# A change to a kernel

A Trainium2 kernel in raw Bass. Each change is traced through the code before it is run; then its result is given, and at the end why.

## The inputs

From the reference program:

~~~python
D_MODEL = 1024
BATCH = 1
SEQ = 2048
DEPTH = 2
DEC_BATCH = 8
DEC_SEQ = 1
PAST_LEN = 2048
PAGE_SIZE = 128
N_HEADS = 16
HEAD_DIM = 64
N_KV_HEADS = 4
Q_PER_KV = N_HEADS // N_KV_HEADS
IDX_HEADS = 8
IDX_DIM = 64
IDX_SCALE = (IDX_HEADS * IDX_DIM) ** -0.5
TOPK_MAX = 256
ROPE_THETA = 500000.0
ROPE_FRACTION = 4
Q_BLOCK = 128
ATTN_SIZES = (N_HEADS * HEAD_DIM, N_KV_HEADS * HEAD_DIM, N_KV_HEADS * HEAD_DIM,
              IDX_HEADS * IDX_DIM, IDX_DIM, IDX_HEADS)
ATTN_PROJ = sum(ATTN_SIZES)
ATTN_SPLITS = tuple(int(s) for s in np.cumsum(ATTN_SIZES)[:-1])
D_RNN = D_MODEL
RG_BLOCKS = 8
RG_BLOCK_W = D_RNN // RG_BLOCKS
CONV_W = 4
RG_C = 8.0
N_GROUPS = 4
EXPERTS_PER_GROUP = 8
N_EXPERTS = N_GROUPS * EXPERTS_PER_GROUP
TOPK_IN_GROUP = 2
D_EXPERT = 256
MOE_BLOCK = 128
N_ATTN = (DEPTH + 1) // 2
N_REC = DEPTH // 2
EPS = 1e-6
kernel_name = 'dsa_rglru_hier_moe_adaln_step'
~~~

The reference program's inputs, by name, type and shape:

~~~text
x_prompt: float32 [1, 2048, 1024]
x_sample: float32 [8, 1, 1024]
cache_k: float32 [1, 160, 128, 4, 64]
cache_v: float32 [1, 160, 128, 4, 64]
cache_kidx: float32 [1, 160, 128, 64]
state_h: float32 [1, 8, 1024]
state_conv: float32 [1, 8, 3, 1024]
page_table: int32 [8, 16]
c_prompt: float32 [1, 1024]
c_sample: float32 [8, 1024]
ada_w: float32 [2, 1024, 6144]
ada_b: float32 [2, 6144]
norm_mix_g: float32 [2, 1024]
norm_ffn_g: float32 [2, 1024]
norm_final_g: float32 [1024]
attn_w_in: float32 [1, 1024, 2120]
attn_w_out: float32 [1, 1024, 1024]
rec_w_in: float32 [1, 1024, 2048]
rec_conv_w: float32 [1, 4, 1024]
rec_conv_b: float32 [1, 1024]
rec_w_a: float32 [1, 8, 128, 128]
rec_b_a: float32 [1, 1024]
rec_w_x: float32 [1, 8, 128, 128]
rec_b_x: float32 [1, 1024]
rec_lambda: float32 [1, 1024]
rec_w_out: float32 [1, 1024, 1024]
moe_w_group: float32 [2, 1024, 4]
moe_b_group: float32 [2, 4]
moe_w_expert: float32 [2, 1024, 32]
moe_b_expert: float32 [2, 32]
moe_w1: float32 [2, 32, 1024, 512]
moe_w2: float32 [2, 32, 256, 1024]
~~~

## The kernel

This version passes the check below. Parts that the changes do not touch are left out, as marked.

~~~python
import itertools
import math
from contextlib import ExitStack
import concourse.bass as bass
import numpy as np
from concourse import mybir
F32 = mybir.dt.float32
BF16 = mybir.dt.bfloat16
I32 = mybir.dt.int32
ALU = mybir.AluOpType
ACT = mybir.ActivationFunctionType
AX = mybir.AxisListType
# ... lines 13 to 15 left out
SEQ = 2048
NT = SEQ // P
# ... lines 18 to 21 left out
H, DH, NKV = 16, 64, 4
GQ = H // NKV
# ... lines 24 to 62 left out
        self.eng, self.sem, self.base, self.n = eng, sem, 0, 0
# ... lines 64 to 69 left out
        self.base, self.n = self.outer + i * per, 0
    def leave(self, turns):
        assert self.n == self.per, (self.n, self.per)
        self.base, self.n = self.outer + turns * self.per, 0
# ... lines 74 to 89 left out
def phase_modulation(nc, T):
    with ExitStack() as ctx, Semaphores(nc, T["whole_run"]) as sems:
# ... lines 92 to 95 left out
        R = 1 + NS
# ... lines 97 to 102 left out
        slab = [pair[:, 0], pair[:, 1], T["KT"][:, :, :].rearrange("p n s -> p (n s)").rearrange("p (k c) -> p k c", k=KC), slab3[:, :, :]]
        res = sb("res", [R, 2, 512])
        ident = T["ident"]
# ... lines 106 to 112 left out
        ident_done = sem("ident")
# ... lines 114 to 185 left out
def norm_modulate(dve, link, h, x, rs, gain, shift):
    link(dve.scalar_tensor_tensor(h, x, rs, gain, ALU.mult, ALU.mult))
    return dve.tensor_tensor(h, h, shift, ALU.add)
def load_modulation(eng, T, l, chunk, prompt_tile, sample_tile, sem):
    for half in range(2):
        cols = slice(half * 512, half * 512 + 512)
        eng.dma_start(prompt_tile[:, cols], T["mods"][l, chunk * 2 + half, 0:1, :].broadcast_to([P, 512])).then_inc(sem, 16)
        eng.dma_start(sample_tile[0:NS, cols], T["mods"][l, chunk * 2 + half, 1:1 + NS, :]).then_inc(sem, 16)
NPRE = 10
EARLY = list(range(2, NPRE))
def phase_project(nc, T):
    CH = [(0, 512), (512, 1024), (1024, 1536), (1536, 2048), (2048, C_END)]
    NCH, BANKS = len(CH), 3
    SEGS = 2 * NCH
    CUTS = {m: -(-(m + 1) * P // 512) for m in EARLY}
    L = {m: (m + 1) * P for m in EARLY}
    PIECES = {m: IH * CUTS[m] for m in EARLY}
    WIDE = NPRE * P
    def by_act(m):
        return m % 2 == 1
    def order(m):
        return EARLY.index(m)
    def before(m):
# ... lines 209 to 219 stand in the diff
        s, of = s - first, last - first
        return range(n * s // of, n * (s + 1) // of)
    def pairs_at(m, g):
# ... lines 223 to 230 stand in the diff
        return 2 * j + half, slice(512 * c, min(512 * c + 512, L[m])), (k - 1 if half else k - 2 * CUTS[m] + 1)
    with ExitStack() as ctx, Semaphores(nc, T["whole_run"], ("out_done0", "out_done1")) as sems:
        def sb(name, shape, dt=F32):
            return ctx.enter_context(nc.sbuf_tensor("project_" + name, shape, dt))
        def sem(name):
            return sems("project_" + name)
        w, w_in = T["project_w"], T["project_w_in"]
        gain = sb("gain", [P, D])
        shift = sb("shift", [P, D])
        x = sb("x", [P, 2, D])
        h = sb("h", [P, 2, D])
        hT = sb("hT", [P, 2, KC, P])
        proj = sb("proj", [P, 2, C_END])
        rope = sb("rope", [P, NT + 1, 2 * ROT])
        rot = sb("rot", [P, 29, ROT])
        ss = sb("ss", [P, 2])
        rs = sb("rs", [P, 2])
        qi_rows = sb("qi_rows", [P, 520])
        wi = sb("wi", [P, IH])
        qiT = sb("qiT", [P, IH // 2, P])
        relu = sb("relu", [P, 2, 512])
        score = sb("score", [P, 3, WIDE])
        causal = sb("causal", [P, P])
# ... lines 254 to 260 left out
        ident, KT, kiT, V1 = T["ident"], T["KT"], T["kiT"], T["V1"]
# ... lines 262 to 272 left out
        (consts, qi_in, scaled, qi_turned, qiT_ready, dotted, relud, summed, asked, balanced, hidden, hide_out) = (sem(n) for n in (
            "consts", "qi_in", "scaled", "qi_turned", "qiT_ready", "dotted", "relud", "summed", "asked", "balanced", "hidden", "hide_out"))
# ... lines 275 to 279 left out
            if rows == P:
                return T[name + "_prompt"][t * P:(t + 1) * P]
            return T[name + "_sample"][0:NS]
        with nc.Block() as block:
            @block.sync
            def _(sp):
                def modulation(chunk, tile_, row, rows, s):
                    for half in range(2):
                        cols = slice(half * 512, half * 512 + 512)
                        part = T["mods"][0, chunk * 2 + half, row:row + rows, :]
                        sp.dma_start(tile_[:, cols], part.broadcast_to([P, 512]) if rows == 1 else part).then_inc(s, 16)
                def load(t, b, rows):
                    wait(sp, x_used, t - 1)
                    sp.dma_start(x[0:rows, b], rows_at("x", t, rows)).then_inc(x_in[b], 16)
                modulation(1, gain, 0, 1, mod_in)
                modulation(0, shift, 0, 1, mod_in)
                sp.dma_start(h[:, 0, :], T["norm_mix_g"][0:1, :].broadcast_to([P, D])).then_inc(mod_in, 16)
                load(*tiles[0])
                sp.dma_start(rope[:, 0:NT], T["rope"][0:SEQ].rearrange("(t p) r -> p t r", p=P)).then_inc(mod_in, 16)
                sp.dma_start(rope[0:NS, NT], T["rope"][SEQ:SEQ + NS]).then_inc(mod_in, 16)
                load(*tiles[1])
                for m in range(2):
                    sp.wait_ge(consts, 4)
                    sp.dma_start(T["hides"][m, :, 0:(m + 1) * P], hide[:, (1 - m) * P:2 * P]).then_inc(hide_out, 16)
# ... lines 304 to 310 stand in the diff
                        sp.dma_start(qi_rows[:, :], T["qs"][m * P:(m + 1) * P, D:D + 520]).then_inc(qi_in, 16)
                    if t == NT - 2:
                        sp.wait_ge(x_used, NT)
                        modulation(1, gain[0:NS, :], 1, NS, mod_s_in)
                        modulation(0, shift[0:NS, :], 1, NS, mod_s_in)
                        sp.dma_start(x[0:NS, 1, :], T["norm_mix_g"][0:1, :].broadcast_to([NS, D])).then_inc(mod_s_in, 16)
                    for m in EARLY:
                        if SEGS * t < search_span(m)[1] <= SEGS * (t + 1):
                            sp.wait_ge(hidden, order(m) + 1)
                            sp.dma_start(T["hides"][m, :, 0:L[m]], hide[:, 0:L[m]]).then_inc(hide_out, 16)
                sp.wait_ge(hide_out, 16 * NPRE)
            @block.gpsimd
            def _(pool):
                pool.memset(V1[:, :, :, DH:P], 1.0).then_inc(v_copied, 1)
                pool.memset(causal[:, :], 0.0).then_inc(consts, 1)
                pool.wait_ge(consts, 1)
                pool.affine_select(out=causal[:, :], in_=causal[:, :], compare_op=ALU.is_ge, fill=MASKED,
                                   base=0, pattern=[[-1, P]], channel_multiplier=1).then_inc(consts, 1)
                def link(_):
                    pool.drain()
                def start(t, b, rows):
                    pool.wait_ge(squared, t + 1)
                    norm_rstd(pool, link, rs[0:rows, b:b + 1], ss[0:rows, b:b + 1],
# ... lines 334 to 355 left out
            def _(act):
# ... lines 357 to 361 left out
                def keep_turned(t, b, rows):
                    act.wait_ge(h_turned, t + 1)
                    act.wait_ge(squared, t + 1)
                    act.activation(hT[:, b, :, 0:rows], psT[:, :, 0:rows], ACT.Copy).then_inc(hT_ready, 1)
                def keep_keys(t):
                    act.wait_ge(k_turned, t + 1)
                    act.activation(KT[:, :, t * P:(t + 1) * P], psK[:, 0:2, :], ACT.Copy).then_inc(kT_copied, 1)
                    for half in range(2):
                        act.activation(kiT[half * DH:(half + 1) * DH, t * P:(t + 1) * P], psK[0:DH, 2, :],
                                       ACT.Copy).then_inc(kT_copied, 1)
                def keep_projected(t, b, rows, c):
# ... lines 373 to 376 left out
                        act.wait_ge(k_turned, t - 1)
                        act.wait_ge(v_copied, t)
                    act.activation(proj[0:rows, b, c0:c1], pj[0:rows, (t * NCH + c) % BANKS, 0:c1 - c0], ACT.Copy).then_inc(evac, 1)
                def take_index_queries(m):
                    act.wait_ge(qi_turned, order(m) + 1)
                    act.activation(qiT[:, :, :], aux[:, 0, :].rearrange("p (k q) -> p k q", q=P), ACT.Copy).then_inc(qiT_ready, 1)
                def rectify(m, pair):
                    for k in (2 * pair, 2 * pair + 1):
                        n = before(m) + k
                        h_, keys, earlier = piece(m, k)
                        act.wait_ge(dotted, n + 1)
                        wait(act, summed, n - 1)
                        act.activation(relu[:, k % 2, 0:keys.stop - keys.start], aux[:, k % 2, 0:keys.stop - keys.start], ACT.Relu).then_inc(relud, 1)
                def weigh(m, r):
                    act.wait_ge(asked, asked_before(m) + r + 1)
                    act.activation(passed[:, 1, 0:L[m]], score[:, order(m) % 3, 0:L[m]], ACT.Sign, bias=cand[:, 1:2].bitcast(F32),
                                   accum_out=balance[:, :]).then_inc(balanced, 1)
                start(*tiles[0])
                keep_turned(*tiles[0])
                for t, b, rows in tiles:
                    if t < NT:
                        start(*tiles[t + 1])
                    for s in range(SEGS):
# ... lines 400 to 408 stand in the diff
                            keep_turned(*tiles[t + 1])
                        for m in EARLY:
                            for pair in pairs_at(m, t * SEGS + s):
                                rectify(m, pair)
                        for m in EARLY:
                            for r in rounds_at(m, t * SEGS + s):
                                if by_act(m) and r < 31:
                                    weigh(m, r)
            @block.vector
            def _(dve):
                def link(_):
                    dve.drain()
                def normed(t, b, rows):
                    dve.wait_ge(rstd_done, t + 1)
                    wait(dve, h_turned, t - 1)
                    if rows == P:
                        norm_modulate(dve, link, h[:, b], x[:, b], rs[:, b:b + 1], gain[:, :], shift[:, :]).then_inc(x_used, 1)
                    else:
                        dve.wait_ge(mod_s_in, 16 * 5)
                        link(dve.scalar_tensor_tensor(h[0:rows, b], x[0:rows, b], rs[0:rows, b:b + 1], gain[0:rows, :], ALU.mult, ALU.mult))
                        link(dve.tensor_tensor(h[0:rows, b], h[0:rows, b], x[0:rows, 1 - b], ALU.mult))
                        dve.tensor_tensor(h[0:rows, b], h[0:rows, b], shift[0:rows, :], ALU.add).then_inc(x_used, 1)
                def turn_heads(t, b, rows):
                    dve.wait_ge(evac, t * NCH + NCH)
                    for c0, nh, r0 in ((0, H + NKV, 0), (C_QI, IH + 1, H + NKV)):
# ... lines 434 to 446 left out
                def scale_weights(m):
                    dve.wait_ge(qi_in, 16 * (order(m) + 1))
                    dve.tensor_scalar(wi[:, :], qi_rows[:, 512:520], IDX_SCALE, None, ALU.mult).then_inc(scaled, 1)
                    dve.drain()
                def add_up(m, pair):
                    n0, buf = before(m), order(m) % 3
# ... lines 453 to 464 left out
                def search(m, r):
                    v = int(by_act(m))
                    at, out, marks = score[:, order(m) % 3, 0:L[m]], hide[:, 0:L[m]], passed[:, v, 0:L[m]]
# ... lines 468 to 476 left out
                    if r == 0:
# ... lines 478 to 480 left out
                        if by_act(m):
# ... lines 482 to 484 left out
                    elif r < 32 and by_act(m):
# ... lines 486 to 494 left out
                    elif r == 32 and by_act(m):
# ... lines 496 to 511 left out
                        dve.tensor_tensor(oth, oth, stp, ALU.bitwise_and)
                        dve.drain()
                        dve.tensor_tensor(cnd, cnd, oth, ALU.bitwise_xor)
                    elif r == 33:
                        dve.wait_ge(hide_out, 16 * (2 + order(m)))
                        counted(threshold, ALU.is_gt)
                        dve.tensor_scalar(out, at, threshold, None, ALU.is_equal)
                        dve.tensor_scalar(cnt, cnt, -float(TOPK), None, ALU.add)
                    elif r == 34:
                        dve.drain()
                        dve.tensor_tensor_scan(marks, out, out, cnt, ALU.add, ALU.bypass)
                    elif r == 35:
                        dve.drain()
                        dve.scalar_tensor_tensor(out, marks, 0.0, out, ALU.is_gt, ALU.mult)
                    elif r == 36:
                        dve.drain()
                        dve.scalar_tensor_tensor(out, at, threshold, out, ALU.is_lt, ALU.add)
                        dve.drain()
                        dve.tensor_scalar(out, out, -BIG, None, ALU.mult).then_inc(hidden, 1)
                dve.wait_ge(mod_in, 16 * 7)
                link(dve.tensor_tensor(gain[:, :], gain[:, :], h[:, 0], ALU.mult))
                normed(*tiles[0])
                dve.wait_ge(consts, 2)
                dve.memset(hide[:, 0:P], 0.0).then_inc(consts, 1)
# ... lines 536 to 553 stand in the diff
                turn_heads(*tiles[NT])
            @block.tensor
            def _(pe):
                pe.wait_ge(w_in, 16 * KC)
                def turn(t, b, rows):
                    pe.wait_ge(x_used, t + 1)
                    wait(pe, hT_ready, t)
                    pe.sem_inc(spare, 1)
                    for k in range(KC):
                        last = pe.transpose(psT[:, k, 0:rows], h[0:rows, b, k * P:(k + 1) * P], ident[0:rows, 0:rows])
                    last.then_inc(h_turned, 1)
                def turn_keys(t, b):
                    pe.wait_ge(roped, t + 1)
                    wait(pe, kT_copied, 3 * t)
                    for n in range(NKV // 2):
                        pe.transpose(psK[:, n, :], proj[:, b, C_K + n * P:C_K + (n + 1) * P], ident[:, :])
                    pe.transpose(psK[0:DH, 2, :], proj[:, b, C_KI:C_WI], ident[:, :]).then_inc(k_turned, 1)
                def turn_index_queries(m):
                    pe.wait_ge(qi_in, 16 * (order(m) + 1))
                    wait(pe, relud, before(m))
                    for k in range(IH // 2):
                        last = pe.transpose(aux[:, 0, k * P:(k + 1) * P], qi_rows[:, k * P:(k + 1) * P], ident[:, :])
                    last.then_inc(qi_turned, 1)
                def index(m, pair):
                    n0 = before(m)
                    if pair == 0:
                        pe.wait_ge(qiT_ready, order(m) + 1)
                        pe.wait_ge(kT_copied, 3 * (m + 1))
                    wait(pe, relud, n0 + 2 * pair)
                    for k in (2 * pair, 2 * pair + 1):
                        h_, keys, earlier = piece(m, k)
                        r = slice(h_ % 2 * DH, h_ % 2 * DH + DH)
                        pe.matmul(aux[:, k % 2, 0:keys.stop - keys.start], qiT[r, h_ // 2, :], kiT[r, keys], start=True, stop=True).then_inc(dotted, 1)
                turn(*tiles[0])
                for t, b, rows in tiles:
                    pe.wait_ge(hT_ready, t + 1)
                    for s in range(SEGS):
                        c, half = divmod(s, 2)
                        c0, c1 = CH[c]
                        if half == 0:
                            wait(pe, evac, t * NCH + c + 1 - BANKS)
                        for k in range(half * KC // 2, (half + 1) * KC // 2):
                            last = pe.matmul(pj[0:rows, (t * NCH + c) % BANKS, 0:c1 - c0], hT[:, b, k, 0:rows], w[:, k, c0:c1],
# ... lines 597 to 605 stand in the diff
                            turn(*tiles[t + 1])
                        for m in EARLY:
                            for pair in pairs_at(m, t * SEGS + s):
                                index(m, pair)
def cum(per, t):
    return sum(per[:t])
def phase_attend(nc, T):
    with ExitStack() as ctx, Semaphores(nc, T["whole_run"], ("y_out",)) as sems:
        def sb(name, shape, dt=F32):
            return ctx.enter_context(nc.sbuf_tensor("attend_" + name, shape, dt))
        def sem(name):
            return sems("attend_" + name)
        ident, KT, kiT, V1 = T["ident"], T["KT"], T["kiT"], T["V1"]
        KTb = sb("KTb", [P, NKV // 2, SEQ], BF16)
        w_out = sb("w_out", [P, KC, D])
        gate = sb("gate", [P, D])
        identb = sb("identb", [P, 1, P], BF16)
        causal = sb("causal", [P, P])
        q_rows = sb("q_rows", [P, D])
        qi_rows = sb("qi_rows", [P, 520])
        wi = sb("wi", [P, IH])
        qT = sb("qT", [P, 3, H // 2, P])
        qTb = sb("qTb", [P, H // 2, P], BF16)
# ... lines 629 to 639 left out
        half_hide = [sb(f"half_hide{half}", [P, 2 * SEQ - P], BF16) for half in range(2)]
# ... lines 641 to 668 left out
        I = [0 if t < NPRE else IH * c for t, c in zip(TILE, CUTS)]
        S = [NKV * (t + 1) for t in TILE]
# ... lines 671 to 689 left out
        def share_of(n, s, first, last):
            if not first <= s < last:
                return range(0)
            s, of = s - first, last - first
# ... lines 694 to 718 left out
        def rounds_at(i, s, n, of):
            rounds = pieces_at(i, s)
            rounds = range(rounds.start, max(min(rounds.stop, 33), rounds.start))
            return rounds[len(rounds) * n // of:len(rounds) * (n + 1) // of]
# ... lines 723 to 730 left out
        def rows_of_half(half):
            return slice(half * DH, half * DH + DH)
# ... lines 733 to 740 left out
        with nc.Block() as block:
# ... lines 742 to 747 left out
                    wide = P * (TILE[m] + 1)
                    sp.dma_start(hide_of(m)[:, 0:wide], T["hides"][TILE[m], :, 0:wide]).then_inc(hide_in[early_before(m) % 2], 16)
                sp.dma_start(q_rows[:, :], T["qs"][rows_at(0), 0:D]).then_inc(q_in, 16)
                sp.sem_inc(spare, 1)
                for half in range(2):
                    sp.dma_start(gate[:, half * 512:half * 512 + 512],
                                 T["mods"][0, 4 + half, 0:1, :].broadcast_to([P, 512])).then_inc(const_in, 16)
                for k in range(KC):
                    sp.dma_start(w_out[:, k, :], T["attn_w_out"][k * P:(k + 1) * P, :]).then_inc(const_in, 16)
                for i in steps():
                    if early(i + 2):
                        load_hide(i + 2)
                    if late(i + 3):
                        if late_before(i + 3):
                            sp.wait_ge(scaled, late_before(i + 3))
                            sp.wait_ge(qi_turned, late_before(i + 3))
                        sp.dma_start(qi_rows[:, :], T["qs"][rows_at(i + 3), D:D + 520]).then_inc(qi_in, 16)
                    if there(i + 2) and i + 2 > 0:
                        sp.wait_ge(q_turned, i + 2)
                        sp.sem_inc(spare, 1)
                        sp.dma_start(q_rows[:, :], T["qs"][rows_at(i + 2), 0:D]).then_inc(q_in, 16)
                    if there(i - 1):
                        sp.wait_ge(y_done, i - 1)
                        sp.dma_start(x[:, :], T["x_prompt"][rows_at(i - 1), :]).then_inc(x_in, 16)
# ... lines 772 to 787 stand in the diff
                        pool.tensor_copy(half_bias[rows_of_half(half), b, half, :, :],
                                         identb[rows_of_half(half), 0:1, half * DH:half * DH + DH].broadcast_to([DH, H, DH])).then_inc(consts, 1)
                pool.wait_ge(consts, 11)
                def split_hide(m):
                    wait_hide(pool, m)
                    if m > 1:
                        pool.wait_ge(st_filled, sum(S[:m - 1]))
                    for half in range(2):
                        pool.drain()
                        pool.tensor_copy(half_hide[half][rows_of_half(half), m % 2 * SEQ:m % 2 * SEQ + L[m]], hide_of(m)[rows_of_half(half), 0:L[m]]).then_inc(split_done, 1)
                def spread_maxima(m):
                    pool.wait_ge(crossed, 2 * (m + 1))
                    for half in range(2):
                        r = rows_of_half(1 - half)
                        pool.drain()
                        pool.tensor_tensor(half_bias[r, m % 2, half, :, :], identb[r, 0:1, (1 - half) * DH:(2 - half) * DH].broadcast_to([DH, H, DH]),
                                           othermax[r, :].rearrange("p (h a) -> p h a", a=1).broadcast_to([DH, H, DH]), ALU.mult).then_inc(diag_done, 1)
                def residual(m):
                    pool.wait_ge(y_copied, 2 * (m + 1))
                    if m == 0:
                        pool.wait_ge(const_in, 16 * (KC + 2))
                    pool.tensor_tensor(y[:, :], y[:, :], gate[:, :], ALU.mult)
                    pool.drain()
                    pool.wait_ge(x_in, 16 * (m + 1))
                    pool.tensor_tensor(y[:, :], y[:, :], x[:, :], ALU.add).then_inc(y_done, 1)
                    pool.wait_ge(y_done, m + 1)
                    pool.sem_inc(spare, 1)
                    pool.dma_start(T["xa"][rows_at(m), :], y[:, :]).then_inc(y_out, 16)
                def narrow(m):
                    pool.wait_ge(qT_ready, 4 * (m + 1))
                    pool.tensor_copy(qTb[:, :, :], qT[:, m % 3]).then_inc(qTb_ready, 1)
                for i in steps():
                    if there(i + 1):
                        split_hide(i + 1)
                        spread_maxima(i + 1)
                    if there(i - 1):
                        residual(i - 1)
                    if there(i + 2):
                        narrow(i + 2)
                pool.wait_ge(y_out, 16 * NT)
# ... lines 828 to 833 stand in the diff
                        g = sum(S[:i]) + k
                        act.wait_ge(st_filled, g + 1)
                        act.wait_ge(pv_done, g + 1)
                        act.activation(PT[:, g % 4, :], big[:, g % 4, :], ACT.Exp).then_inc(exped, 1)
                def copy_out(i, j):
                    for n in range(2):
                        act.wait_ge(pv_done, 4 + sum(S[:i]) + (j + 1) * S[i] // 2 - (1 - n))
                        heads = po[:, n, :].rearrange("p (h q) -> p h q", q=P)
                        at = (2 * j + n) * GQ // 2
                        for half in range(2):
                            for dst, a in ((oT, 0), (total, DH)):
                                act.activation(dst[half * DH:(half + 1) * DH, at:at + GQ // 2, :],
                                               heads[a:a + DH, half:GQ:2, :], ACT.Copy).then_inc(o_copied, 1)
                def take_projection(i):
                    for half in range(2):
                        act.wait_ge(projected, 2 * i + half + 1)
                        if half == 0 and i:
                            act.wait_ge(y_out, 16 * i)
                        act.activation(y[:, half * 512:half * 512 + 512], aux[:, half, :], ACT.Copy).then_inc(y_copied, 1)
                def take_index_queries(m):
                    act.wait_ge(qi_turned, late_before(m) + 1)
                    act.activation(qiT[:, :, :], aux[:, 0, :].rearrange("p (k q) -> p k q", q=P), ACT.Copy).then_inc(qiT_ready, 1)
                def rectify(m, pair):
# ... lines 857 to 866 left out
                def take_queries(m):
                    act.wait_ge(q_turned, m + 1)
                    for half in range(2):
                        for r in range(2):
                            src = turned[half * DH:(half + 1) * DH].rearrange("p (j r c) q -> p r j c q", r=2, c=2)
                            dst = qT[r * DH:(r + 1) * DH, m % 3].rearrange("p (j c f) q -> p f j c q", c=2, f=2)
                            act.activation(dst[:, half], src[:, r], ACT.Copy, scale=DH ** -0.5).then_inc(qT_ready, 1)
                for i in steps():
                    for s in range(slots(i)):
                        if there(i):
                            exponentials(i, s)
                        if s == 0 and there(i - 1) and middle(i) == 0:
                            copy_out(i - 1, 1)
                        if s == middle(i):
                            if there(i - 1):
                                take_projection(i - 1)
                            if there(i):
                                copy_out(i, 0)
                            if late(i + 3):
                                take_index_queries(i + 3)
                        pairs, parts = pairs_at(i, s), parts_at(i, s)
                        units = len(unit_pairs_at(i, s))
                        for n in range(parts):
                            if units <= n < units + len(pairs):
                                rectify(i + 3, pairs[n - units])
                            if late(i + 2):
                                for r in rounds_at(i, s, n, parts):
                                    if r < 31:
                                        weigh(i + 2, r)
                        if s == 0 and there(i - 1) and middle(i) > 0:
                            copy_out(i - 1, 1)
                    if there(i + 2):
                        take_queries(i + 2)
            @block.vector
# ... lines 901 to 906 stand in the diff
                    h = (2 * j + u % 2) * GQ + g
                    wide = keys.stop - keys.start
                    if u == 0:
                        wait_hide(dve, m)
                    dve.wait_ge(unit_filled, sum(U[:m]) + u + 1)
                    dve.wait_ge(maxed, sum(U[:m]) + u + 1)
                    dve.tensor_tensor_reduce(junk[:, u % 2, 0:wide], aux[:, u % 2, 0:wide], hide_of(m)[:, keys], 1.0, LOWEST,
                                             ALU.add, ALU.max, mx[:, h, c:c + 1]).then_inc(maxed, 1)
                    if u == U[m] - 1:
                        dve.drain()
                        dve.tensor_reduce(negmax[:, :], mx[:, :, 0:CUTS[m]], AX.X, ALU.max, negate=True).then_inc(negmax_done, 1)
                        dve.drain()
                        if m:
                            dve.wait_ge(diag_done, 2 * m)
                        for half in range(2):
                            dve.tensor_copy(othermax[rows_of_half(1 - half), :], negmax[rows_of_half(half), :]).then_inc(crossed, 1)
                def normalise(i, part):
                    dve.wait_ge(o_copied, 16 * (i + 1))
                    if part < 4:
                        dve.reciprocal(total[:, 2 * part:2 * part + 2, :], total[:, 2 * part:2 * part + 2, :])
                    else:
                        dve.drain()
                        dve.tensor_tensor(oT[:, :, :], oT[:, :, :], total[:, :, :], ALU.mult).then_inc(o_normed, 1)
                def scale_weights(m):
                    dve.wait_ge(qi_in, 16 * (late_before(m) + 1))
                    dve.tensor_scalar(wi[:, :], qi_rows[:, 512:520], IDX_SCALE, None, ALU.mult).then_inc(scaled, 1)
                    dve.drain()
# ... lines 934 to 986 left out
                def search(m, r):
                    if r > 32:
                        finish_search(m, r - 33)
                    else:
                        search_with_act(m, r)
# ... lines 992 to 1011 left out
                for i in steps():
                    for s in range(slots(i)):
                        units, pairs = unit_pairs_at(i, s), pairs_at(i, s)
                        parts = parts_at(i, s)
                        for n in range(parts):
                            for r in rounds_at(i, s, n, parts):
                                search(i + 2, r)
# ... lines 1019 to 1024 left out
                            if n == min(len(units), parts - 1) and s == middle(i) and late(i + 3):
                                scale_weights(i + 3)
                            if len(units) <= n < len(units) + len(pairs):
                                add_up(i + 3, pairs[n - len(units)])
                        for r in pieces_at(i, s):
                            if r > 32:
                                search(i + 2, r)
            @block.tensor
            def _(pe):
# ... lines 1034 to 1038 left out
                def biased(i, k):
# ... lines 1040 to 1044 left out
                    for half in range(2):
                        pe.matmul(bank[:, :, half * DH:half * DH + DH], half_hide[half][:, i % 2 * SEQ + b * P:i % 2 * SEQ + (b + 1) * P],
                                  half_bias[:, i % 2, half, n * GQ:(n + 1) * GQ, :].rearrange("p a q -> p (a q)"), start=(half == 0), stop=False)
                def scored_by_keys(i, k):
# ... lines 1049 to 1051 left out
                    pe.matmul(big[:, g % 4, :], KT[r, n // 2, b * P:(b + 1) * P],
                              qT[r, i % 3, n // 2 * GQ:(n // 2 + 1) * GQ, :].rearrange("p a q -> p (a q)"),
                              start=False, stop=True).then_inc(st_filled, 1)
                def with_values(i, k):
# ... lines 1056 to 1060 left out
                    pe.matmul(po[:, n % 2, :], V1[:, b, n, :], PT[:, g % 4, :], start=(b == 0), stop=(b == S[i] // NKV - 1)).then_inc(pv_done, 1)
                def fill(m, v):
# ... lines 1063 to 1065 left out
                    for half in range(2):
                        r = rows_of_half(half)
                        pe.wait_ge(maxed, sum(U[:m]) + 2 * v + half + 1)
                        pe.matmul(aux[:, half, 0:keys.stop - keys.start], qTb[r, j * GQ + g, :], KTb[r, j, keys],
# ... lines 1070 to 1086 left out
                def turn_index_queries(m):
                    pe.wait_ge(qi_in, 16 * (late_before(m) + 1))
                    aux_is_read(m - 3)
                    if sum(I[:m]):
                        pe.wait_ge(relud, sum(I[:m]))
                    for k in range(IH // 2):
                        last = pe.transpose(aux[:, 0, k * P:(k + 1) * P], qi_rows[:, k * P:(k + 1) * P], ident[:, :])
                    last.then_inc(qi_turned, 1)
# ... lines 1095 to 1112 left out
                for i in steps():
                    for s in range(slots(i)):
# ... lines 1115 to 1136 left out
                        if s == middle(i):
                            if there(i - 1):
                                project(i - 1)
                            if late(i + 3):
                                turn_index_queries(i + 3)
# ... lines 1142 to 1145 left out
def phase_sample_index(nc, T):
    with ExitStack() as ctx, Semaphores(nc, T["whole_run"], ("kis_in0", "kis_in1", "kis_in2", "kis_in3")) as sems:
# ... lines 1148 to 1154 left out
        W = PAGE + 1
        R = 1 + NS
        NMOD = 12
        ident, condT = T["ident"], T["condT"]
# ... lines 1159 to 1166 left out
        same = sb("same", [P, NS, NPAGE])
# ... lines 1168 to 1193 left out
        one = sb("one", [1, 32])
# ... lines 1195 to 1217 left out
        with nc.Block() as block:
# ... lines 1219 to 1268 left out
            def _(act):
                for g in range(GROUPS):
# ... lines 1271 to 1273 left out
                    act.activation(kiT[:, g % 2].rearrange("p k q -> p (k q)"), ps_kiT[:, g % 2, :], ACT.Copy).then_inc(kiT_ready, 1)
                def keep_modulation(n):
# ... lines 1276 to 1278 left out
                    act.activation(res[:, n % 2], ps_misc[0:R, :], ACT.Copy).then_inc(res_ready, 1)
                    act.wait_ge(res_ready, n + 1)
                    act.dma_start(T["mods"][1, n:n + 1].rearrange("a r d -> r a d"), res[:, n % 2:n % 2 + 1, :]).then_inc(res_out[n % 2], 16)
                for n in range(NMOD):
# ... lines 1283 to 1285 left out
                    act.activation(part_sums[0:96, n % 2, :], ps_mod[0:96, n % 2, :], ACT.Copy).then_inc(parted, 1)
# ... lines 1287 to 1477 left out
def phase_sample_attend(nc, T):
    with ExitStack() as ctx, Semaphores(nc, T["whole_run"], ("k_in0", "k_in1", "k_in2", "k_in3", "v_in")) as sems:
# ... lines 1480 to 1484 left out
        W = TOPK + 1
        KV = NKV * DH
        SKEW = NS * (P + H)
        ident, idx, blk = T["ident"], T["pick_idx"], T["pick_blk"]
# ... lines 1489 to 1494 left out
        KT = sb("KT", [P, NS, 2, W])
# ... lines 1496 to 1502 left out
        head_in = sb("head_in", [P, NS, NKV])
        head_of = sb("head_of", [P, NKV])
        o_all = sb("o_all", [P, NKV, DH])
# ... lines 1506 to 1526 left out
        with nc.Block() as block:
# ... lines 1528 to 1543 left out
            def _(pool):
# ... lines 1545 to 1552 left out
                pool.affine_select(out=head_in[:, :, :], in_=head_in[:, :, :], compare_op=ALU.is_ge, fill=0.0,
                                   base=0, pattern=[[-H, NS], [-GQ, NKV]], channel_multiplier=1).then_inc(head_done, 1)
                pool.wait_ge(head_done, 2)
                pool.affine_select(out=head_in[:, :, :], in_=head_in[:, :, :], compare_op=ALU.is_ge, fill=0.0,
                                   base=GQ - 1, pattern=[[H, NS], [GQ, NKV]], channel_multiplier=-1).then_inc(head_done, 1)
            @block.scalar
            def _(act):
                act.wait_ge(q_turned, 3)
                for pair in range(2):
                    act.activation(KT[:, :, pair, TOPK], ps_pT[:, 3 * P + pair * NS:3 * P + (pair + 1) * NS], ACT.Copy).then_inc(kT_ready, 1)
                for b in range(NS):
                    act.wait_ge(k_turned, b + 1)
                    act.activation(KT[:, b, :, 0:TOPK], ps_kT[:, b % 2, :].rearrange("p (a k) -> p a k", a=2), ACT.Copy).then_inc(kT_ready, 1)
# ... lines 1566 to 1569 left out
                for half in range(HALVES):
                    act.activation(own_columns(PT[:, half]), ps_pT[:, half * P:(half + 1) * P].rearrange("p (b h) -> p b h", h=H), ACT.Copy).then_inc(pT_ready, 1)
            @block.vector
            def _(dve):
# ... lines 1574 to 1598 left out
                dve.scalar_tensor_tensor(o_all[:, :, :], ps_o[:, 0:KV].rearrange("p (n d) -> p n d", d=DH), total[:, 0:1],
                                         head_of[:, :].rearrange("p (n a) -> p n a", a=1).broadcast_to([P, NKV, DH]), ALU.mult, ALU.mult)
# ... lines 1601 to 1612 left out
            def _(pe):
# ... lines 1614 to 1628 left out
                def dots(b):
# ... lines 1630 to 1632 left out
                    for pair in range(2):
                        last = pe.matmul(ps_s[:, 0:W], qm[:, pair, b * P:(b + 1) * P], KT[:, b, pair, :],
# ... lines 1635 to 1662 left out
def phase_route(nc, T, l, src):
    with ExitStack() as ctx, Semaphores(nc, T["whole_run"]) as sems:
# ... lines 1665 to 1668 left out
        ident, dest_i, share, plan = T["ident"], T["dest"], T["share"], T["plan"]
# ... lines 1670 to 1674 left out
        both = room[:, 0:2, :].rearrange("p a (b n) -> p (a b) n", n=D)
        gain, shift = both[:, 0:2, :], both[:, 2:4, :]
        in_block = both[:, :, :].rearrange("p a n -> p (a n)")[:, 0:2 * NTT * NBR].rearrange("p (k b) -> p k b", b=NBR)
# ... lines 1678 to 1693 left out
        before = sb("before", [P, P], BF16)
# ... lines 1695 to 1727 left out
        def columns(first, last, n):
            return column_f[:, 0:n].rearrange("p (a n) -> p a n", a=1).broadcast_to([P, last - first, n])
        def row_number(first, last):
            return split_f[:, 0, first:last].rearrange("p (k a) -> p k a", a=1).broadcast_to([P, last - first, P])
        with nc.Block() as block:
# ... lines 1733 to 1791 left out
            def _(act):
# ... lines 1793 to 1801 left out
                for t, rows in tiles:
# ... lines 1803 to 1809 left out
                    act.activation(hT[:, t % 2, :, 0:rows], turned[t % 2][:, :, 0:rows], ACT.Copy).then_inc(hT_ready, 1)
# ... lines 1811 to 1815 left out
            def _(dve):
# ... lines 1817 to 1932 left out
                for first, last in ((0, NTT), (NTT, 2 * NTT)):
                    dve.tensor_tensor(in_row[:, first:last, :], row_number(first, last), columns(first, last, P), ALU.is_equal).then_inc(rows_marked, 1)
# ... lines 1935 to 1987 left out
def phase_experts(nc, T, l):
    with ExitStack() as ctx, Semaphores(nc, T["whole_run"], ("x_in0", "x_in1")) as sems:
# ... lines 1990 to 1993 left out
        ident, plan = T["ident"], T["plan"]
# ... lines 1995 to 2024 left out
        with nc.Block() as block:
# ... lines 2026 to 2042 left out
            def _(pool):
# ... lines 2044 to 2050 left out
                def body(b, u, first):
# ... lines 2052 to 2061 left out
            def _(act):
                last_ = last_pair(act)
                act.wait_ge(x_turned, 1)
                act.activation(xT[:, 0], ps_x[:, :, :], ACT.Copy).then_inc(xT_ready, 1)
                def finish(b, u):
                    for half in range(2):
# ... lines 2068 to 2070 left out
                        act.activation(y[:, u, half * 512:half * 512 + 512], ps_y[:, half, :], ACT.Copy).then_inc(y_copied, 1)
                    act.wait_ge(y_copied, 2 * b + 4)
                    act.dma_start(T["yb"][bass.ds(b * BLK, BLK), :], y[:, u]).then_inc(y_out[u], 16)
                def body(b, u, first):
# ... lines 2075 to 2078 left out
                    act.activation(xT[:, 1 - u], ps_x[:, :, :], ACT.Copy).then_inc(xT_ready, 1)
                    if not first:
# ... lines 2081 to 2088 left out
            def _(dve):
                last_ = last_pair(dve)
                dve.sem_inc(silued, 2)
                def body(b, u, first):
# ... lines 2093 to 2101 left out
            def _(pe):
# ... lines 2103 to 2128 left out
                def body(b, u, first):
# ... lines 2130 to 2137 left out
                    if not first:
                        down(b - 1)
                    pe.wait_ge(silued, 2 + b + 1)
                    if not first:
# ... lines 2142 to 2149 left out
def phase_final(nc, T, src):
    DEEP, LATE = 6, 2
    with ExitStack() as ctx, Semaphores(nc, T["whole_run"], tuple(f"y_in{b}" for b in range(DEEP))) as sems:
# ... lines 2153 to 2174 left out
        with nc.Block() as block:
# ... lines 2176 to 2207 left out
            def _(act):
                def weigh(t, b, rows):
                    act.wait_ge(y_in[b], 32 * turn(t))
                    act.activation(y[0:rows, b, 0, :], y[0:rows, b, 0, :], ACT.Copy, scale=share[0:rows, t:t + 1, 0]).then_inc(weighed, 1)
# ... lines 2212 to 2253 left out
def phase_recurrent(nc, T, src, mixed, dst):
    RING = 4
    NCH = NQ * KC
    TO_SCAN, TO_OUT = 3, 4
    with ExitStack() as ctx, Semaphores(nc, T["whole_run"], ("y_in", "y_first_in", "y_s_in")) as sems:
# ... lines 2259 to 2262 left out
        ident, dest_i, share = T["ident"], T["dest"], T["share"]
# ... lines 2264 to 2347 left out
        with nc.Block() as block:
# ... lines 2349 to 2461 left out
            def _(act):
                def weigh_rows(t):
# ... lines 2464 to 2467 left out
                    act.activation(y_of(t)[:, 0, :], y_of(t)[:, 0, :], ACT.Copy, scale=share[:, t:t + 1, 0]).then_inc(weighed, 1)
# ... lines 2469 to 2472 left out
                def keep_turned(t, half):
                    act.wait_ge(h_turned, 2 * t + half + 1)
                    wait(act, gate_done, (t // 2 - 1) * KC)
                    act.activation(hT[:, t // 2 % 2, half * 4:half * 4 + 4, t % 2 * P:t % 2 * P + P], psT[:, :, :], ACT.Copy).then_inc(hT_ready, 1)
                def copy_xb(n):
                    act.wait_ge(xb_done, n + 1)
                    wait(act, conv_done, n - 1)
                    act.activation(xcat[:, n % 2, 4:4 + WB], psAB[:, 1, 0:WB], ACT.Copy).then_inc(xb_copied, 1)
# ... lines 2481 to 2500 left out
                act.activation(y_s, y_s, ACT.Copy, scale=share[0:NS, NT:NT + 1, 0]).then_inc(weighed_s, 1)
# ... lines 2502 to 2507 left out
                act.activation(hT_s[:, :, :], flatT[:, 0:KC * NS].rearrange("p (k b) -> p k b", b=NS), ACT.Copy).then_inc(hT_s_ready, 1)
                squares_of(1)
                for half in range(2):
                    act.wait_ge(projected_s, half + 1)
                    act.activation(proj_s[:, half * D:(half + 1) * D], psO[0:NS, half * 2:half * 2 + 2, :], ACT.Copy).then_inc(copied_s, 1)
# ... lines 2513 to 2880 left out
def build(nc, T):
    with ExitStack() as stack:
# ... lines 2883 to 2889 left out
        with ExitStack() as attention:
            keep("KT", [P, NKV // 2, SEQ], until=attention)
            keep("kiT", [P, SEQ], until=attention)
            keep("V1", [P, NT, NKV, P], until=attention)
# ... lines 2894 to 2934 left out
_OUTS = [("y_prompt", (SEQ, D), (1, SEQ, D)), ("y_sample", (NS, D), (NS, 1, D)),
         ("k_prompt", (SEQ, NKV * DH), (1, 1, SEQ, NKV, DH)), ("v_prompt", (SEQ, NKV * DH), (1, 1, SEQ, NKV, DH)),
         ("kidx_prompt", (SEQ, IDIM), (1, 1, SEQ, IDIM)), ("h_prompt", (1, D), (1, 1, D)),
         ("conv_prompt", (CONV_W - 1, D), (1, 1, CONV_W - 1, D)),
         ("k_sample", (NS, NKV * DH), (1, NS, 1, NKV, DH)), ("v_sample", (NS, NKV * DH), (1, NS, 1, NKV, DH)),
# ... lines 2940 to 2971 left out
~~~

## The check

Each version is built for the chip and then run in the instruction-level simulator with its race detector on. The run must end, and the outputs must be finite and agree with the reference within bounds. A version can fail by a data race, a semaphore race, a deadlock, NaN or inf, wrong values, a read of memory that it has not written, or a refusal by the build. The simulator fills memory that was never written with NaN and refuses most reads of bytes that still belong to an earlier tile.

## Change 1, to the kernel above

~~~diff
--- before.py
+++ after.py
@@ -209,11 +209,12 @@
         return sum(PIECES[e] for e in EARLY if e < m)
     def asked_before(m):
         return 31 * sum(by_act(e) for e in EARLY if e < m)
+    FIRST = dict(zip(EARLY, (40, 50, 62, 72, 88, 98, 116, 126)))
+    LAST = dict(zip(EARLY, (72, 82, 98, 108, 126, 136, 156, 166)))
     def index_start(m):
-        return SEGS * (4 + 3 * (order(m) // 2) + order(m) % 2)
+        return FIRST[m]
     def search_span(m):
-        first = index_start(m) + SEGS
-        return first, min(first + 3 * SEGS, (NT + 1) * SEGS - (0 if by_act(m) else 5))
+        return FIRST[m] + SEGS, LAST[m]
     def share_of(n, s, first, last):
         if not first <= s < last:
             return range(0)
@@ -223,8 +224,10 @@
         return share_of(PIECES[m] // 2, g, index_start(m) + 1, index_start(m) + SEGS)
     def rounds_at(m, g):
         return share_of(37, g, *search_span(m))
-    def turning_at(t):
-        return [m for m in EARLY if index_start(m) == SEGS * t]
+    def turning_at(g):
+        return [m for m in EARLY if index_start(m) == g]
+    def turning_in(t):
+        return [m for m in EARLY if index_start(m) // SEGS == t]
     def piece(m, k):
         j, rest = divmod(k, 2 * CUTS[m])
         c, half = divmod(rest, 2)
@@ -304,7 +307,7 @@
                 for t, b, rows in tiles:
                     if t + 2 <= NT:
                         load(*tiles[t + 2])
-                    for m in turning_at(t + 1):
+                    for m in turning_in(t + 1):
                         wait(sp, qi_turned, order(m))
                         wait(sp, scaled, order(m))
                         sp.wait_ge(out_done[m % 2], 16 * 6 * (m // 2 + 1))
@@ -400,9 +403,8 @@
                         c, half = divmod(s, 2)
                         if half:
                             keep_projected(t, b, rows, c)
-                        if s == 0:
-                            for m in turning_at(t):
-                                take_index_queries(m)
+                        for m in turning_at(t * SEGS + s):
+                            take_index_queries(m)
                         if s == 3 and t:
                             keep_keys(t - 1)
                         if s == 7 and t < NT:
@@ -536,18 +538,21 @@
                 dve.tensor_copy(hide[:, P:2 * P], causal[:, :]).then_inc(consts, 1)
                 for t, b, rows in tiles:
                     for s in range(SEGS):
-                        if s == 0 and t:
+                        g = t * SEGS + s
+                        if s == 1 and t:
                             turn_heads(*tiles[t - 1])
-                            for m in turning_at(t):
-                                scale_weights(m)
-                        if s == 1 and t < NT:
+                        for m in turning_at(g):
+                            scale_weights(m)
+                        if s == 5 and t < NT:
                             normed(*tiles[t + 1])
-                        g = t * SEGS + s
+                        asking = [(m, r) for m in EARLY for r in rounds_at(m, g) if by_act(m)]
+                        counting = [(m, r) for m in EARLY for r in rounds_at(m, g) if not by_act(m)]
+                        if asking:
+                            search(*asking[0])
                         for m in EARLY:
                             for pair in pairs_at(m, g):
                                 add_up(m, pair)
-                        now = [[(m, r) for r in rounds_at(m, g)] for m in EARLY if rounds_at(m, g)]
-                        for both in itertools.zip_longest(*now):
+                        for both in itertools.zip_longest(counting, asking[1:]):
                             for mr in both:
                                 if mr:
                                     search(*mr)
@@ -597,9 +602,8 @@
                                              start=(k == 0), stop=(k == KC - 1))
                         if half:
                             last.then_inc(proj_done, 1)
-                        if s == 0:
-                            for m in turning_at(t):
-                                turn_index_queries(m)
+                        for m in turning_at(t * SEGS + s):
+                            turn_index_queries(m)
                         if s == 3 and t:
                             turn_keys(t - 1, 1 - b)
                         if s == 7 and t < NT:
@@ -772,16 +776,10 @@
             @block.gpsimd
             def _(pool):
                 pool.memset(causal[:, :], 0.0).then_inc(consts, 1)
-                pool.wait_ge(consts, 1)
+                pool.tensor_copy(identb[:, 0, :], ident[:, :]).then_inc(consts, 1)
+                pool.drain()
                 pool.affine_select(out=causal[:, :], in_=causal[:, :], compare_op=ALU.is_ge, fill=MASKED,
                                    base=0, pattern=[[-1, P]], channel_multiplier=1).then_inc(consts, 1)
-                pool.tensor_copy(identb[:, 0, :], ident[:, :]).then_inc(consts, 1)
-                for n in range(NKV // 2):
-                    pool.tensor_copy(KTb[:, n, :], KT[:, n, :]).then_inc(consts, 1)
-                for half in range(2):
-                    pool.drain()
-                    pool.memset(half_hide[half][rows_of_half(1 - half), :], 1.0).then_inc(consts, 1)
-                pool.wait_ge(consts, 7)
                 for half in range(2):
                     for b in range(2):
                         pool.drain()
@@ -828,6 +826,7 @@
             @block.scalar
             def _(act):
                 act.sem_inc(exped, 4)
+                act.activation(KTb[:, 0, :], KT[:, 0, :], ACT.Copy).then_inc(consts, 1)
                 act.wait_ge(consts, 11)
                 def exponentials(i, s):
                     for k in (2 * s, 2 * s + 1):
@@ -901,6 +900,9 @@
             def _(dve):
                 dve.sem_inc(maxed, 2)
                 dve.sem_inc(summed, 4)
+                dve.tensor_copy(KTb[:, 1, :], KT[:, 1, :]).then_inc(consts, 1)
+                for half in range(2):
+                    dve.memset(half_hide[half][rows_of_half(1 - half), :], 1.0).then_inc(consts, 1)
                 dve.wait_ge(consts, 11)
                 def largest(m, u):
                     j, g, c, keys = unit_pair(m, u // 2)
~~~

### Trace

1. Hunks in order.
- 209: `FIRST`/`LAST` tables replace the computed `index_start` and `search_span`.
- 223: `turning_at` takes a segment; `turning_in` takes a tile.
- 304: sync loads of `qi_rows` by `turning_in(t + 1)`; semaphores `qi_turned`, `scaled`, `out_done`, `qi_in`.
- 400: scalar copies `aux` bank 0 to `qiT` at segment g.
- 536: vector: `turn_heads` moves from s=0 to s=1, `normed` from s=1 to s=5, `scale_weights` goes to segment g, and the first asking round goes ahead of `add_up`.
- 597: tensor `turn_index_queries` at segment g.
- 772, 828, 901: attend constants. Pool keeps causal, `identb` and `half_bias`; scalar takes `KTb[:,0]`; vector takes `KTb[:,1]` and the `half_hide` ones; semaphore `consts`.

2. Tables. `SEGS` = 10, tiles 0..16, g 0..169. Pairs run in [FIRST+1, FIRST+10), search in [FIRST+10, LAST).
- m=2: pairs 41-49, search 50-71.
- m=3: 51-59, 60-81.
- m=4: 63-71, 72-97.
- m=5: 73-81, 82-107.
- m=6: 89-97, 98-125.
- m=7: 99-107, 108-135.
- m=8: 117-125, 126-155.
- m=9: 127-135, 136-165.
The last index is 165 < 170, so all 37 rounds are issued. Even searches are disjoint from each other, and so are odd ones.

3. `score[:, order(m) % 3]`: does a later m overwrite a live buffer? Buffer 0: m=2 ends at 71, m=5 adds from 73 and is searched to 107, m=8 adds from 117. Buffer 1: m=3 ends at 81, m=6 adds from 89 and ends at 125, m=9 adds from 127. Buffer 2: m=4 ends at 97, m=7 adds from 99. The scalar reader `weigh` has finished, because the vector's later rounds depend on `balanced`. Closed.

4. `aux` bank 0 and `qiT`: turning at 40, 50, 62, 72, 88, 98, 116, 126. Each comes after the previous m's last pair (49, 59, 71, 81, 97, 107, 125). `wait(pe, relud, before(m))` needs all earlier pieces rectified; these were issued in earlier segments by all three engines. Tensor and scalar both turn before their pairs in a segment. The `qiT` overwrite waits `qi_turned`, which follows `relud` of every earlier matmul. `wi` is overwritten by `scale_weights(m)` after the last `add_up` of the previous m, with a drain before the next reader. Closed.

5. Sync loads of `qi_rows`. Tiles of FIRST: 4,5,6,7,8,9,11,12, so they are issued in iterations 3,4,5,6,7,8,10,11. Could sync block something that its own wait needs?
- Iteration 4, m=3: `qi_turned` 1 (g=40), `out_done[1]` for tile 3, whose `turn_heads(3)` is at g=41. Needed at g=50.
- Iteration 7, m=6: `qi_turned` 4 (g=72), tile 6 outputs (`turn_heads(6)` at g=71). Then hide of m=2 (hidden at 71). Needed at 88.
- Iteration 8, m=7: `qi_turned` 5 (g=88), then hide of m=3 (g=81). Needed at 98.
- Iteration 10, m=8: `qi_turned` 6 (g=98), tile 8 outputs (g=91); hide of m=5 (g=107). Needed at 116.
- Iteration 11, m=9: `qi_turned` 7 (g=116). Needed at 126.
Every `load(t + 2)` is issued after waits met before the scalar's `start(t + 2)` in tile t+1: load(10) follows g=72 and is needed at g=90; load(11) follows g=88, needed at 100; load(13) follows g=107, needed at 120; load(16) follows g=135, needed at 150. No cycle.

6. The `hide` buffer. Round 33 waits `16 * (2 + order(m))`. m=3 has 22 segments, round 33 in slot 20, g=80: hide of m=2 goes out in iteration 7, after g=72. m=4 (26 segments) round 33 at slot 23, g=95: m=3's goes out in iteration 8, after g=88. m=5 at 105 needs m=4's from iteration 9 (g=97). m=6 (28 segments) at 98+25=123 needs iteration 10. m=7 at 133 needs iteration 12 (g=125). m=8 (30 segments) at 153 needs iteration 13 (g=135). m=9 at 163 needs iteration 15 (g=155). The filter `SEGS * t < LAST <= SEGS * (t + 1)` catches 72,82,98,108,126,136,156,166 in t=7,8,9,10,12,13,15,16, in order, once each. The final count is 2+8 = `NPRE`. The wait is for the full sum, so partial increments cannot meet it. Rounds 33 to 36 of two tiles never interleave. Closed.

7. The asking round ahead of `add_up`. Does it deadlock with `rectify`? Scalar in segment g rectifies, then weighs. The vector's `asking[0]` of round r needs `balanced` for round r-1, weighed in segment g-1 or earlier. Scalar's segment g-1 needs only vector work of g-1. Then `add_up` needs `relud`, and `rectify` needs `summed` of earlier pairs only. `asking[1:]` follow after the scalar's `weigh`. Since odd searches are disjoint, `asked_before(m) + r + 1` counts in issue order. Closed.

8. Round 0 used to follow `turn_heads` at s=0; now is the last `add_up` result drained before it is read? Even m: 50, 72, 98 and 126 are also turning segments, so `scale_weights` with its `dve.drain()` runs first. Odd m: 60, 82, 108 and 136 have no turning. At g=59 `add_up(3, 3)` is followed by search(2, 15), since 37*9//22=15. A counting round needs its count before it moves the candidate, so a drain within it is expected, but its lines are left out. The same holds at 81, 107 and 135. The scalar reads `score` only after `asked`. This leaves some residual doubt.

9. `turn_heads(t-1)` at s=1: tensor's `turn_keys` waits `roped` at s=3. `normed(t+1)` at s=5: tensor's `turn` waits `x_used` at s=7. `turn_heads` needs earlier evacuation, and `normed` needs `rstd_done` and an earlier `h_turned`. `normed(15)` is at g=145, so sync's `x_used` 16 is met and the modulation loads, including the one into `x[0:NS, 1]`, come after it. `normed(16)` at g=155 waits `mod_s_in`. Closed.

10. Attend `consts`. Pool memset 1, `identb` 1, affine 1, `half_bias` 4 = 7; scalar 1; vector 1+2 = 3. Total 11, and the printed waits are all for 11, the full sum, so increment order does not matter. The removed waits were 1 and 7. A lower wait by the tensor engine in left-out lines cannot be excluded.

11. Pool hazards: memset, `identb` copy, `pool.drain()`, affine on `causal`; then a drain before each `half_bias` copy, which reads `identb` on its own partitions. The Trainium skill's GPSIMD engine reference warns about a Pool instruction reading partitions that a different core wrote; here each core reads its own partitions, and the drain covers completion. Closed.

12. `KTb` and `half_hide` readers. `KTb` feeds `fill` with `qTb`, written by `narrow` on pool after `pool.wait_ge(consts, 11)`; that orders both converters before it. `half_hide` ones lie on the other partitions than `split_hide` writes, and `split_hide` also follows wait 11. fp32 to bf16 copies by scalar and vector in SBUF are legal, and the memset starts at partition 0 or 64. `KT` is complete from the previous phase. No allocation grows.

13. Weighing. No certain fault was found. The riskiest access is the reuse of `score` by `add_up(5)` at g=73 after m=2's last round at g=71, closed by `LAST` = 72, vector program order and the `dve.drain()` after that round's read of `score`. Remaining risk sits in unseen drains and any unseen lower wait on `consts`. The forecast is that the version passes.

Verdict before the run: it passes the check (chance of passing: 84 in 100).

### Result

The version passed the check. It also gave the right result on a Trainium2 chip.

## Why change 1 passed

A near version failed with a data race:

~~~text
RaceCondition: Serialization hazard (Pool instruction with Q7 core 4 reading SBUF partitions 64-79 then Pool instruction with Q7 core 0 reading SBUF partitions 64-79): the earlier instruction is Pool instruction #169 and engine Pool is only synchronized with Pool instructions through #168 when the current instruction issues; two Q7 cores both reading, or both writing, the same 16 SBUF partitions at the same time can corrupt data and hang the Pool engine (seen on trn2 hardware). Make the Pool engine wait for the earlier instruction's completion before it issues the current one.
Earlier instruction:
[cut]
~~~

From that version to this one:

~~~diff
--- before.py
+++ after.py
@@ -783,4 +783,5 @@
                 for half in range(2):
                     for b in range(2):
+                        pool.drain()
                         pool.tensor_copy(half_bias[rows_of_half(half), b, half, :, :],
                                          identb[rows_of_half(half), 0:1, half * DH:half * DH + DH].broadcast_to([DH, H, DH])).then_inc(consts, 1)
~~~

The easiest place to break is Pool's constant setup, where the change removes `pool.wait_ge(consts, 7)`. The `affine_select` on `causal` spans all 128 partitions from 0, so core 4 reads 64-79. The `half_bias` copy for `half` = 1 uses `rows_of_half(half)`, which starts at partition 64. Cores are counted from the operand's start, so core 0 reads 64-79 of `identb`. Different tensors do not help: the rule, taken from the message, concerns two cores on the same 16 partitions.

The `pool.drain()` inside `for b in range(2)` finishes the `affine_select` before any of the four copies issues. The near version lacks only that drain. Its message names core 4, then core 0, both reading 64-79, with Pool synchronised only through #168. Instruction #169 is likely the `affine_select`, since the drain above it covers the memset and the `identb` copy. The two `half` = 0 copies between them do not wait for core 4.

The new schedule holds as well. The `score` buffers, the searches of each parity and the `hide` stores do not overlap. The `consts` increments sum to 7 + 1 + 3 = 11, the value of every printed wait on it in the new setup.

The trace in hindsight. The forecast was right. Step 11 decided the Pool part by citing the drain before each `half_bias` copy, but one reason in it is false: "here each core reads its own partitions". The `half` = 1 copy starts at 64, so core 0 serves 64-79, which core 4 served in the `affine_select`; the drain alone closes this. The spans, slots, load order and increments in steps 2, 5, 6 and 10 recount correctly. Steps 3 and 13 take the start of a pair window for the first `add_up`: m=5, m=6 and m=7 have 8 pairs over 9 segments, so `share_of` gives the first segment none and they add from g=74, 90 and 100, not 73, 89 and 99; the conclusion stands. Step 13 named the `score` reuse as the riskiest access and missed the partition hazard. Steps 8 and 10 rested on left-out lines; the simulator pass settles both doubts for the checker: no missing drain before the read of `score`, and no harmful lower wait on `consts`. The chip run gave the right result.

To carry over. When a wait between Pool instructions is removed, map each operand's cores from its own start partition. Where a full-height instruction is followed by one that starts at 64, check that a drain or wait separates them, even if both only read and the tensors differ.
